# A change to a kernel

A Trainium2 kernel in Tile. Each change is traced through the code before it is run; then its result is given, and at the end why.

## The inputs

From the reference program:

~~~python
D_MODEL = 1024
BATCH = 1
SEQ = 1024
DEPTH = 1
DEC_BATCH = 8
DEC_SEQ = 4
PAST_LEN = 8192
PAGE_SIZE = 128
D_MIX = D_MODEL
D_POOL = D_MIX // 4
POOL_WINDOWS = (2, 4, 8, 16)
POOL_GROUPS = len(POOL_WINDOWS)
POOL_GC = D_POOL // POOL_GROUPS
POOL_PAST = max(POOL_WINDOWS) - 1
D_SCONV = (D_MIX - D_POOL) // 2
D_CCONV = D_MIX - D_POOL - D_SCONV
SCONV_K = 3
CCONV_K = 31
FFN_K = 3
D_FF = ((8 * D_MODEL // 3 + 127) // 128) * 128
D_IN = D_POOL + 3 * D_SCONV + 2 * D_CCONV
EPS = 1e-6
kernel_name = "hybrid_pool_shortconv_conformer_decoder_step"
_drawn_inputs = setup_inputs
def setup_inputs(seed: int = 0) -> dict:
    key = jax.random.key(seed)
    ks = iter(jax.random.split(key, 32))
    def nrm(shape, s):
        return jax.random.normal(next(ks), shape, jnp.float32) * s
    return {
        "x_prompt": nrm((BATCH, SEQ, D_MODEL), 1.0),
        "x_sample": nrm((DEC_BATCH, DEC_SEQ, D_MODEL), 1.0),
        "c_prompt": nrm((BATCH, D_MODEL), 1.0),
        "c_sample": nrm((DEC_BATCH, D_MODEL), 1.0),
        "state_pool": nrm((DEPTH, DEC_BATCH, POOL_PAST, D_POOL), 1.0),
        "state_sconv": nrm((DEPTH, DEC_BATCH, SCONV_K - 1, D_SCONV), 1.0),
        "state_cconv": nrm((DEPTH, DEC_BATCH, CCONV_K - 1, D_CCONV), 0.5),
        "state_ffn": nrm((DEPTH, DEC_BATCH, FFN_K - 1, 2 * D_FF), 1.0),
        "w_ada": nrm((DEPTH, D_MODEL, 6 * D_MODEL), 0.5 * D_MODEL ** -0.5),
        "b_ada": nrm((DEPTH, 6 * D_MODEL), 0.01),
        "g_mix_pre": 1.0 + nrm((DEPTH, D_MODEL), 0.05),
        "g_mix_post": 1.0 + nrm((DEPTH, D_MODEL), 0.05),
        "g_ffn_pre": 1.0 + nrm((DEPTH, D_MODEL), 0.05),
        "g_ffn_post": 1.0 + nrm((DEPTH, D_MODEL), 0.05),
        "w_in": nrm((DEPTH, D_MODEL, D_IN), D_MODEL ** -0.5),
        "pool_w": nrm((DEPTH, POOL_GROUPS, POOL_GC, POOL_GC), POOL_GC ** -0.5),
        "pool_scale": 1.0 + nrm((DEPTH, D_POOL), 0.1),
        "sconv_w": nrm((DEPTH, SCONV_K, D_SCONV), SCONV_K ** -0.5),
        "cconv_w": nrm((DEPTH, CCONV_K, D_CCONV), CCONV_K ** -0.5),
        "cconv_b": nrm((DEPTH, D_CCONV), 0.01),
        "cln_g": 1.0 + nrm((DEPTH, D_CCONV), 0.05),
        "cln_b": nrm((DEPTH, D_CCONV), 0.01),
        "w_out": nrm((DEPTH, D_MIX, D_MODEL), D_MIX ** -0.5),
        "w_up": nrm((DEPTH, D_MODEL, 2 * D_FF), D_MODEL ** -0.5),
        "ffn_conv_w": nrm((DEPTH, FFN_K, 2 * D_FF), FFN_K ** -0.5),
        "w_down": nrm((DEPTH, D_FF, D_MODEL), D_FF ** -0.5),
    }
def setup_inputs(seed=0):
    import zlib
    import numpy as np
    out = dict(_drawn_inputs(seed))
    spreads = {}
    factors = {'b_ada': 2.889,
     'g_mix_post': 3.58,
     'g_ffn_post': 3.922,
     'pool_scale': 3.739,
     'cconv_b': 8.0,
     'cln_g': 8.0,
     'cln_b': 60.472}
    for name, (base, spread) in spreads.items():
        noise = np.random.default_rng([zlib.crc32(name.encode()), seed]).standard_normal(out[name].shape)
        drawn = base * np.exp(spread * noise) if base else spread * noise
        out[name] = __import__('jax').numpy.asarray(drawn.astype(out[name].dtype))
    for name, factor in factors.items():
        out[name] = (out[name] * factor).astype(out[name].dtype)
    return out
~~~

## The kernel

This version passes the check below. Parts that the changes do not touch are left out, as marked.

~~~python
from contextlib import ExitStack
import numpy as np
import concourse.bass as bass
import concourse.tile as tile
from concourse import mybir
from concourse.masks import make_identity
from concourse._compat import with_exitstack
F32 = mybir.dt.float32
F32R = mybir.dt.float32r
AF = mybir.ActivationFunctionType
ALU = mybir.AluOpType
PSUM = bass.MemoryType.PSUM
P = 128
D = 1024
KT = D // P
NPR = 1024
NS, ST = 8, 4
T = NPR + NS * ST
CW = T // 3
NT = 9
FF = 2816
FT = FF // P
EPS = 1e-6
M_POOL, M_HB, M_BG, M_CG, M_AC, M_BC = 0, 2, 5, 8, 11, 14
POOL_W = (2, 4, 8, 16)
PP, SP_, CP = 15, 2, 30
# ... lines 27 to 30 left out
PAR_OFF = {}
_o = 0
for _n, _w in PAR_LAYOUT:
    PAR_OFF[_n] = (_o, _w)
    _o += _w
NPAR = _o
def tile_rows(i):
    return P if i < 8 else NS * ST
@with_exitstack
def body(ctx: ExitStack, tc: tile.TileContext, a, o):
    nc = tc.nc
    act, dve, pool, pe, sync = nc.scalar, nc.vector, nc.gpsimd, nc.tensor, nc.sync
    const = ctx.enter_context(tc.tile_pool(name="const", bufs=1))
    stream = ctx.enter_context(tc.tile_pool(name="stream", bufs=2))
    small = ctx.enter_context(tc.tile_pool(name="small", bufs=4))
    bd_cm = tc.tile_pool(name="bd", bufs=1, reuse_waits="tile")
# ... lines 47 to 49 left out
    par = const.tile([P, NPAR], F32, name="par")
    sync.dma_start(par, a["par"])
    def pr(name, i=None):
        off, w = PAR_OFF[name]
        return par[:, off:off + w] if i is None else par[:, off + i:off + i + 1]
    scT = const.tile([P, KT, 32], F32, name="scT")
    pool.memset(scT, 0.0)
    act.activation(scT[:, :, 0:9], cT, AF.Silu)
    ident = const.tile([P, P], F32, name="ident")
# ... lines 59 to 65 stand in the diff
    aT = [const.tile([P, KT, 9], F32, name=f"aT{i}") for i in range(2)]
    bT = [const.tile([P, KT, 9], F32, name=f"bT{i}") for i in range(2)]
    x1d = tc.dram_tile([T, D], F32, name="x1d")
# ... lines 69 to 74 stand in the diff
        raw = stream.tile([P, 1024], F32, name="raw")
        hi = stream.tile([P, 1024], F32R, name="whi")
        lo = stream.tile([P, 1024], F32R, name="wlo")
        if shape == 3:
            sync.dma_start(raw.rearrange("p (k m) -> p k m", m=P), src)
        else:
            sync.dma_start(raw, src)
        act.copy(hi, raw)
        dve.tensor_tensor(out=lo, in0=raw, in1=hi.bitcast(F32), op=ALU.subtract)
        if shape == 3:
            return hi.rearrange("p (k m) -> p k m", m=P), lo.rearrange("p (k m) -> p k m", m=P)
        return hi, lo
    def rstd_of(ss, rows, scale):
        ms = small.tile([P, 1], F32, name="ms")
        dve.tensor_scalar(out=ms[:rows], in0=ss[:rows], scalar1=scale, scalar2=EPS, op0=ALU.mult, op1=ALU.add)
        r = small.tile([P, 1], F32, name="rs")
        pool.tensor_tensor(out=r[:rows], in0=ms[:rows], in1=nhalf[:rows, 0:1], op=ALU.pow)
        return r
    def ada_chunk(wpool, blk, j):
# ... lines 94 to 96 left out
        ps = psb()
# ... lines 98 to 103 left out
        pt = psb()
        pe.transpose(pt[:, 0:P], ad, ident)
        pv = pt[:, 0:P].rearrange("p (g r) -> p g r", r=32)
        off = PAR_OFF[bname][0]
        bias = par[:, off + 4 * j:off + 4 * j + 4].unsqueeze(2).broadcast_to([P, 4, 9])
        goff = PAR_OFF[gname][0]
        gb = par[:, goff + 2 * j:goff + 2 * j + 2].unsqueeze(2).broadcast_to([P, 2, 9])
        dve.tensor_tensor(out=bT[blk][:, 2 * j:2 * j + 2, :], in0=pv[:, 0:2, 0:9], in1=bias[:, 0:2], op=ALU.add)
        tmp = wpool.tile([P, 2, 9], F32, name="adt")
        dve.tensor_tensor(out=tmp, in0=pv[:, 2:4, 0:9], in1=bias[:, 2:4], op=ALU.add)
        dve.scalar_tensor_tensor(out=aT[blk][:, 2 * j:2 * j + 2, :], in0=tmp, scalar=1.0, in1=gb,
                                 op0=ALU.add, op1=ALU.mult)
    hh = bd.tile([P, KT, T], F32R, name="hh")
# ... lines 117 to 172 stand in the diff
        return t.rearrange("p (c n) -> p c n", n=CW)
    def ps_parts(ps):
        return (ps[:, 0:2, 0:CW], ps[:, 2, 0:320], ps[:, 2, 320:CW].rearrange("p (s t) -> p s t", t=ST))
    def flat_parts(t):
        return (t[:, 0:704].rearrange("p (c n) -> p c n", n=CW), t[:, 704:NPR],
                t[:, NPR:T].rearrange("p (s t) -> p s t", t=ST))
    def ext_parts(e, past):
        w = past + ST
        return (e[:, past:past + 704].rearrange("p (c n) -> p c n", n=CW), e[:, past + 704:past + NPR],
                e[:, past + NPR:past + NPR + NS * w].rearrange("p (s w) -> p s w", w=w)[:, :, past:w])
    def ext_state(e, past):
        w = past + ST
        return e[:, past + NPR:past + NPR + NS * w].rearrange("p (s w) -> p s w", w=w)[:, :, 0:past]
    def ext_new(e, past):
        w = past + ST
        return e[:, NPR:NPR + 9 * w].rearrange("p (s w) -> p s w", w=w)[:, :, 0:past]
# ... lines 189 to 194 stand in the diff
            e = p1.tile([P, NPR + 9 * (CP + ST)], F32, name=f"cext{t}")
            pool.memset(e[:, 0:CP], 0.0)
            sync.dma_start(ext_state(e, CP), a["st_cc"][t])
            cext.append(e)
        sst = p1.tile([P, 3, NS, SP_], F32, name="sst")
        sync.dma_start(sst, a["st_sc"])
# ... lines 201 to 255 stand in the diff
            pool.memset(u[:, 0:PP], 0.0)
            sync.dma_start(ext_state(u, PP), a["st_p"][p])
            for d, s in zip(ext_parts(u, PP), ps_parts(ps)):
                act.copy(d, s)
# ... lines 260 to 265 stand in the diff
            allr = slice(0, 128)
            if p == 0:
                dbl(B, u, 1, 1, lo_)
                dbl(A, u, 1, 1, hi_)
                dbl(B, A, 2, 3, hi_)
                halves = ((lo_, B, 2), (hi_, B, 4))
            else:
                dbl(A, u, 1, 1, allr)
                dbl(B, A, 2, 3, allr)
                dbl(A, B, 4, 7, allr)
                dbl(B, A, 8, 15, hi_)
                halves = ((lo_, A, 8), (hi_, B, 16))
            pl = w1056()
            fo = PAR_OFF["pfix"][0] + 16 * p
            for rows, S, w in halves:
                dve.tensor_tensor(out=S[rows, PP:PP + 16], in0=S[rows, PP:PP + 16], in1=par[rows, fo:fo + 16], op=ALU.mult)
                dve.scalar_tensor_tensor(out=pl[rows, 0:NPR], in0=S[rows, PP:PP + NPR], scalar=1.0 / w,
# ... lines 283 to 313 stand in the diff
                ch = p1.tile([P, 2, 2048], F32, name="adaw")
                sync.dma_start(ch, a["adag"][c])
                for kk in range(2):
                    k = 2 * c + kk
                    for j in range(4):
                        pe.matmul(g[32 * j:32 * j + 32, :], lhsT=scT[:, k, :], rhs=ch[:, kk, 512 * j:512 * (j + 1)],
                                  start=(k == 0), stop=(k == KT - 1), tile_position=(0, 32 * j))
            gb = w1056()
# ... lines 322 to 364 stand in the diff
        Gs = wpool.tile([NS * ST, D], F32, name="Gs", bufs=1)
        sync.dma_start(G, gd[0:1, which * D:(which + 1) * D].broadcast_to([P, D]))
        sync.dma_start(Gs, gd[1:9, which * D:(which + 1) * D].unsqueeze(1).broadcast_to([NS, ST, D]))
        return G, Gs
    def y_split(wpool, src, k, g):
        hi = wpool.tile([P, 384], F32R, name="yhi", bufs=4)
        lo = wpool.tile([P, 384], F32R, name="ylo", bufs=4)
        n = 384 if g < 2 else 256
        s = src[:, k, 384 * g:384 * g + n]
# ... lines 374 to 381 left out
    def proj_k(ps, i, g, ys, wk, first, last):
        hi, lo = ys
        whi, wlo = wk
        cs = slice(P * (i - 3 * g), P * (i - 3 * g) + P)
        if i == 8:
            passes = ((hi, whi), (hi, wlo))
        else:
            passes = ((hi, whi), (lo, whi), (hi, wlo))
        for n, (s, w) in enumerate(passes):
            for c in range(2):
                pe.matmul(ps[:, c, :], lhsT=s[:, cs], rhs=w[:, 512 * c:512 * (c + 1)],
                          start=(first and n == 0), stop=(last and n == len(passes) - 1))
    def post(wpool, i, ps, G, Gs, xsrc):
        rows = tile_rows(i)
# ... lines 396 to 402 stand in the diff
            dve.tensor_tensor(out=t[0:32], in0=pf[0:32], in1=t[0:32], op=ALU.add)
            src, g = t[0:32], Gs
# ... lines 405 to 422 stand in the diff
                if k not in res:
                    hi = p2.tile([P, D], F32R, name=f"rh{k}", bufs=1)
                    lo = p2.tile([P, D], F32R, name=f"rl{k}", bufs=1)
                    raw = stream.tile([P, 1024], F32, name="raw")
                    sync.dma_start(raw, a["w_out"][k])
                    act.copy(hi, raw)
                    dve.tensor_tensor(out=lo, in0=raw, in1=hi.bitcast(F32), op=ALU.subtract)
                    res[k] = (hi, lo)
                return res[k]
# ... lines 432 to 486 stand in the diff
    with tc.tile_pool(name="p3", bufs=1, reuse_waits="tile") as p3:
        fst = p3.tile([P, 2 * FT, 9, 2], F32, name="fst")
        sync.dma_start(fst, a["st_f"])
        exts = []
        for i in range(2):
# ... lines 492 to 501 stand in the diff
            act.activation(acc[:, 0:1072], e[:, 2:1074], AF.Copy, scale=par[:, wo + 2:wo + 3])
            for k in (1, 0):
                dve.scalar_tensor_tensor(out=acc[:, 0:1072], in0=e[:, k:k + 1072], scalar=par[:, wo + k:wo + k + 1],
# ... lines 505 to 530 stand in the diff
    psB_cm.__exit__(None, None, None)
    psD = ctx.enter_context(tc.tile_pool(name="psD", bufs=4, space=PSUM, reuse_waits="tile"))
    p4 = ctx.enter_context(tc.tile_pool(name="p4", bufs=2, reuse_waits="tile"))
    G, Gs = load_gate(p4, 1)
    for g in range(3):
        tiles = (3 * g, 3 * g + 1, 3 * g + 2) if g < 2 else (8, 6, 7)
        pss = {}
        blocks = [(0, 1)] + [(k,) for k in range(2, FT - 2)] + [(FT - 2, FT - 1)]
        for blk in blocks:
            yw = [(k, y_split(p4, ff, k, g), split_stream(a["w_down"][k], 2)) for k in blk]
            for i in tiles:
                if i not in pss:
                    pss[i] = psD.tile([P, 2, 512], F32, name="psd")
                for k, ys, wk in yw:
# ... lines 545 to 551 stand in the diff
    "x": (T, D), "cT": (P, KT, 9), "par": (P, NPAR), "ada": (2, 4, P, KT, 512), "adag": (4, P, 2, 2048),
    "gateb": (P, 512), "gateg": (P, 512), "w_in": (17, P, KT, P), "w_out": (KT, P, D), "w_up": (2 * FT, P, KT, P),
    "w_down": (FT, P, D), "pw": (P, 2, P), "st_cc": (3, P, NS, CP), "st_sc": (P, 3, NS, SP_), "st_p": (2, P, NS, PP),
    "st_f": (P, 2 * FT, 9, 2),
}
OUTS = {
    "y": (T, D), "n_p": (2, P, 9, PP), "n_sc": (P, 3, 9, SP_), "n_cc": (3, P, 9, CP), "n_f": (P, 2 * FT, 9, 2),
}
# ... lines 560 to 562 left out
def lay_out(i):
# ... lines 564 to 581 left out
    par = {}
    for n, (s, q) in (("b1", (bs[0], bs[1])), ("b2", (bs[3], bs[4]))):
        par[n] = np.stack([feat(s).reshape(P, 4, 2), feat(q).reshape(P, 4, 2)], 2).reshape(P, 16)
# ... lines 585 to 599 left out
    pw = np.zeros((P, 2, P), f32)
# ... lines 601 to 627 left out
    pp, sp = state(res["out_n_p"], True, PP)
    psc, ssc = state(res["out_n_sc"], False, SP_)
    pcc, scc = state(res["out_n_cc"], True, CP)
    pf, sf = state(res["out_n_f"], False, 2)
    return (y[None, 0:NPR], y[NPR:].reshape(NS, ST, D), pp, psc, pcc, pf, sp, ssc, scc, sf)
~~~

## The check

Each version is built for the chip and then run in the instruction-level simulator with its race detector on. The run must end, and the outputs must be finite and agree with the reference within bounds. A version can fail by a data race, a semaphore race, a deadlock, NaN or inf, wrong values, a read of memory that it has not written, or a refusal by the build. The simulator fills memory that was never written with NaN and refuses most reads of bytes that still belong to an earlier tile. Tile gives a tile its slot at its first write; tiles of one tag take their slots in the order in which the code first writes them, while other ready work may be reordered; a deadlock over slots is found when the kernel is built. The race detector takes semaphore waits and drains, with what follows from them, as order. Queue order serves between TensorE's matmuls and transposes, except in the row-tile case below; on another engine it does not order a compute instruction's write after an earlier compute instruction's read, whatever the distance. It also counts as data races, when nothing orders them, two engines on one PSUM bank and 32-partition quadrant, reads included; two matmuls from different row tiles of one tiling mode into one bank and quadrant; and two Pool instructions in which different Q7 cores both read or both write the same 16 partitions, the cores being counted from each operand's start partition. A wait on an engine's compute instruction covers its earlier compute instructions. Most reads of SBUF or PSUM bytes last written under another tensor's name are refused, padding included.

## Change 1, to the kernel above

~~~diff
--- before.py
+++ after.py
@@ -59,7 +59,7 @@
     make_identity(nc, ident)
     ones = const.tile([P, P], F32, name="ones")
     dve.memset(ones, 1.0 / 384.0)
-    one1 = const.tile([1, P], F32, name="one1")
+    one1 = const.tile([P, P], F32, name="one1")
     dve.memset(one1, 1.0)
     nhalf = const.tile([P, 11], F32, name="nhalf")
     dve.memset(nhalf, -0.5)
@@ -69,6 +69,11 @@
     gd = tc.dram_tile([9, 2048], F32, name="gd")
     psB_cm = tc.tile_pool(name="psB", bufs=2, space=PSUM)
     psB = psB_cm.__enter__()
+    psA_cm = tc.tile_pool(name="psA", bufs=2, space=PSUM, reuse_waits="tile")
+    psA = psA_cm.__enter__()
+    ctx.enter_context(tc.manual_schedule(engines={mybir.EngineType.PE}))
+    def psa():
+        return psA.tile([P, 3, 512], F32, name="psa")
     def psb():
         return psB.tile([P, 512], F32, name="psb")
     def split_stream(src, shape):
@@ -117,56 +122,63 @@
     hl = bd.tile([P, KT, T], F32R, name="hl")
     ya_cm = tc.tile_pool(name="ya", bufs=1, side="right")
     ya = ya_cm.__enter__()
+    lnp_cm = tc.tile_pool(name="lnp", bufs=1, side="right")
+    lnp = lnp_cm.__enter__()
     yb = ya.tile([P, KT, T], F32, name="yb")
-    with tc.tile_pool(name="p0", bufs=2) as p0:
-        for i in range(NT):
-            rows = tile_rows(i)
-            xt = p0.tile([P, D], F32, name="xt", bufs=3)
-            sync.dma_start(xt[:rows], a["x"][i * P:i * P + rows, :])
-            junk = p0.tile([P, D], F32, name="junk", bufs=1)
-            ss = small.tile([P, 1], F32, name="ss")
-            act.activation(junk[:rows], xt[:rows], AF.Square, accum_out=ss[:rows])
-            r = rstd_of(ss, rows, 1.0 / D)
-            xn = p0.tile([P, D], F32, name="xn")
-            dve.tensor_scalar(out=xn[:rows], in0=xt[:rows], scalar1=r[:rows], scalar2=None, op0=ALU.mult)
-            for q in range(2):
-                pt = psb()
-                pv = pt.rearrange("p (k n) -> p k n", n=P)[:, :, 0:rows]
-                for kk in range(4):
-                    k = 4 * q + kk
-                    pe.transpose(pv[:, kk, :], xn[:rows, k * P:(k + 1) * P], ident[:rows, :rows])
-                dst = yb[:, 4 * q:4 * q + 4, i * P:i * P + rows]
-                if q == 0:
-                    act.copy(dst, pv)
-                else:
-                    dve.tensor_copy(dst, pv)
-        for j in range(4):
-            ada_chunk(p0, 0, j)
-            for k in (2 * j, 2 * j + 1):
-                dve.tensor_scalar(out=yb[:, k, 0:NPR], in0=yb[:, k, 0:NPR], scalar1=aT[0][:, k, 0:1],
-                                  scalar2=bT[0][:, k, 0:1], op0=ALU.mult, op1=ALU.add)
-            sv = yb[:, 2 * j:2 * j + 2, NPR:T].rearrange("p k (s t) -> p k s t", t=ST)
-            for op, m in ((ALU.mult, aT[0]), (ALU.add, bT[0])):
-                mb = m[:, 2 * j:2 * j + 2, 1:9].unsqueeze(3).broadcast_to([P, 2, NS, ST])
-                dve.tensor_tensor(out=sv, in0=sv, in1=mb, op=op)
-            for k in (2 * j, 2 * j + 1):
-                act.copy(hh[:, k, :], yb[:, k, :])
-                dve.tensor_tensor(out=hl[:, k, :], in0=yb[:, k, :], in1=hh[:, k, :].bitcast(F32), op=ALU.subtract)
-    psA_cm = tc.tile_pool(name="psA", bufs=2, space=PSUM, reuse_waits="tile")
-    psA = psA_cm.__enter__()
-    def psa():
-        return psA.tile([P, 3, 512], F32, name="psa")
-    def mm_k(ps, hi, lo, k, nk, ah, al, cs=(0, 1, 2)):
-        for n, (w, h) in enumerate(((hi, ah), (hi, al), (lo, ah))):
+    p0_cm = tc.tile_pool(name="p0", bufs=2)
+    p0 = p0_cm.__enter__()
+    for i in range(NT):
+        rows = tile_rows(i)
+        xt = p0.tile([P, D], F32, name="xt", bufs=3)
+        sync.dma_start(xt[:rows], a["x"][i * P:i * P + rows, :])
+        junk = p0.tile([P, D], F32, name="junk", bufs=1)
+        ss = small.tile([P, 1], F32, name="ss")
+        act.activation(junk[:rows], xt[:rows], AF.Square, accum_out=ss[:rows])
+        r = rstd_of(ss, rows, 1.0 / D)
+        xn = p0.tile([P, D], F32, name="xn")
+        dve.tensor_scalar(out=xn[:rows], in0=xt[:rows], scalar1=r[:rows], scalar2=None, op0=ALU.mult)
+        for q in range(2):
+            pt = psb()
+            pv = pt.rearrange("p (k n) -> p k n", n=P)[:, :, 0:rows]
+            for kk in range(4):
+                k = 4 * q + kk
+                pe.transpose(pv[:, kk, :], xn[:rows, k * P:(k + 1) * P], ident[:rows, :rows])
+            dst = yb[:, 4 * q:4 * q + 4, i * P:i * P + rows]
+            if q == 0:
+                act.copy(dst, pv)
+            else:
+                dve.tensor_copy(dst, pv)
+    def make_h(j):
+        for k in (2 * j, 2 * j + 1):
+            dve.tensor_scalar(out=yb[:, k, 0:NPR], in0=yb[:, k, 0:NPR], scalar1=aT[0][:, k, 0:1],
+                              scalar2=bT[0][:, k, 0:1], op0=ALU.mult, op1=ALU.add)
+        sv = yb[:, 2 * j:2 * j + 2, NPR:T].rearrange("p k (s t) -> p k s t", t=ST)
+        for op, m in ((ALU.mult, aT[0]), (ALU.add, bT[0])):
+            mb = m[:, 2 * j:2 * j + 2, 1:9].unsqueeze(3).broadcast_to([P, 2, NS, ST])
+            dve.tensor_tensor(out=sv, in0=sv, in1=mb, op=op)
+        for k in (2 * j, 2 * j + 1):
+            act.copy(hh[:, k, :], yb[:, k, :])
+            dve.tensor_tensor(out=hl[:, k, :], in0=yb[:, k, :], in1=hh[:, k, :].bitcast(F32), op=ALU.subtract)
+    def mm_k(ps, w, k, ah, al, cs=(0, 1, 2)):
+        hi, lo = w
+        for n, (wt, h) in enumerate(((hi, ah), (hi, al), (lo, ah))):
             for c in cs:
-                pe.matmul(ps[:, c, 0:CW], lhsT=w[:, k, :], rhs=h[:, k, c * CW:(c + 1) * CW],
-                          start=(k == 0 and n == 0), stop=(k == nk - 1 and n == 2))
-    def mm_tile(src):
-        hi, lo = split_stream(src, 3)
-        ps = psa()
-        for k in range(KT):
-            mm_k(ps, hi, lo, k, KT, hh, hl)
-        return ps
+                pe.matmul(ps[:, c, 0:CW], lhsT=wt[:, k, :], rhs=h[:, k, c * CW:(c + 1) * CW],
+                          start=(k == 0 and n == 0), stop=(k == KT - 1 and n == 2))
+    ada_chunk(p0, 0, 0)
+    make_h(0)
+    w_b, w_a = split_stream(a["w_in"][M_BC], 3), split_stream(a["w_in"][M_AC], 3)
+    ps_b, ps_a = psa(), psa()
+    for j in range(1, 4):
+        ada_chunk(p0, 0, j)
+        make_h(j)
+        for k in (2 * j - 2, 2 * j - 1):
+            mm_k(ps_b, w_b, k, hh, hl)
+            mm_k(ps_a, w_a, k, hh, hl)
+    for ps, w in ((ps_b, w_b), (ps_a, w_a)):
+        for k in (6, 7):
+            mm_k(ps, w, k, hh, hl)
+    p0_cm.__exit__(None, None, None)
     def flat(ps):
         return ps[:, :, 0:CW]
     def v3(t):
@@ -189,6 +201,43 @@
     def acc_parts(t):
         v = t[:, 1026:1026 + 48].rearrange("p (s w) -> p s w", w=6) if t.shape[1] >= 1074 else None
         return (t[:, 0:704].rearrange("p (c n) -> p c n", n=CW), t[:, 704:NPR], v[:, :, 0:ST])
+    sq_rows = lnp.tile([P, CW], F32, name="row")
+    rs_rows = lnp.tile([P, CW], F32, name="row2")
+    def ln_mean():
+        for c in range(3):
+            yv = yb[:, 5:8, c * CW:(c + 1) * CW]
+            pm = psb()
+            for j in range(3):
+                pe.matmul(pm[:, 0:CW], lhsT=ones, rhs=yv[:, j, :], start=(j == 0), stop=(j == 2))
+            dve.tensor_tensor(out=yv, in0=yv, in1=pm[:, 0:CW].unsqueeze(1).broadcast_to([P, 3, CW]), op=ALU.subtract)
+    def ln_var():
+        pv = psb()
+        for c in range(3):
+            rw = slice(32 * c, 32 * c + 1)
+            for j in range(3):
+                sq = lnp.tile([P, CW], F32, name="sq", bufs=2)
+                act.activation(sq, yb[:, 5 + j, c * CW:(c + 1) * CW], AF.Square)
+                pe.matmul(pv[rw, 0:CW], lhsT=ones[:, 0:1], rhs=sq, start=(j == 0), stop=(j == 2), tile_position=(0, 32 * c))
+        for c in range(3):
+            rw = slice(32 * c, 32 * c + 1)
+            act.copy(sq_rows[rw, :], pv[rw, 0:CW])
+            vt = small.tile([32, 11], F32, name="vt")
+            sync.dma_start(vt, sq_rows[rw, :])
+            dve.tensor_scalar(out=vt, in0=vt, scalar1=EPS, scalar2=None, op0=ALU.add)
+            rt = small.tile([32, 11], F32, name="rt")
+            pool.tensor_tensor(out=rt, in0=vt, in1=nhalf[0:32, :], op=ALU.pow)
+            sync.dma_start(rs_rows[rw, :], rt)
+    def ln_apply():
+        for c in range(3):
+            yv = yb[:, 5:8, c * CW:(c + 1) * CW]
+            rw = slice(32 * c, 32 * c + 1)
+            pr_ = psb()
+            pe.matmul(pr_[:, 0:CW], lhsT=one1[rw, :], rhs=rs_rows[rw, :], start=True, stop=True, tile_position=(32 * c, 0))
+            dve.tensor_tensor(out=yv, in0=yv, in1=pr_[:, 0:CW].unsqueeze(1).broadcast_to([P, 3, CW]), op=ALU.mult)
+            for j in range(3):
+                act.activation(yv[:, j, :], yv[:, j, :], AF.Silu, scale=pr("clg", j), bias=pr("clb", j))
+    man_cm = tc.manual_schedule(engines={mybir.EngineType.DVE, mybir.EngineType.Activation})
+    man_cm.__enter__()
     with tc.tile_pool(name="p1", bufs=1, reuse_waits="tile") as p1:
         cext = []
         for t in range(3):
@@ -201,55 +250,43 @@
         pw = p1.tile([P, 2, P], F32, name="pw")
         sync.dma_start(pw, a["pw"])
         nsc = p1.tile([P, 3, 9, SP_], F32, name="nsc")
+        cscr = p1.tile([P, 992], F32, name="cscr")
         def w1056():
             return p1.tile([P, T], F32, name="w1056", bufs=3)
         def glu(t, ps_b, ps_a):
             sg = w1056()
             act.activation(v3(sg), flat(ps_b), AF.Sigmoid)
+            yield
             for d, s, g in zip(ext_parts(cext[t], CP), ps_parts(ps_a), flat_parts(sg)):
                 dve.tensor_tensor(out=d, in0=s, in1=g, op=ALU.mult)
+            y, off = yb[:, 5 + t, :], PAR_OFF["cw"][0] + 31 * t
+            act.activation(y[:, 0:NPR], cext[t][:, 0:NPR], AF.Identity, scale=par[:, off:off + 1], bias=pr("cb", t))
             sync.dma_start(o["n_cc"][t], ext_new(cext[t], CP))
+            yield
         def conv31(t):
             e, y = cext[t], yb[:, 5 + t, :]
             off = PAR_OFF["cw"][0] + 31 * t
-            act.activation(y[:, 0:NPR], e[:, 0:NPR], AF.Identity, scale=par[:, off:off + 1], bias=pr("cb", t))
+            ev = e[:, CP + NPR:CP + NPR + NS * 34].rearrange("p (s w) -> p s w", w=34)
+            scr = cscr[:, 0:992].rearrange("p (s t k) -> p s t k", t=ST, k=31)
+            wb = par[:, off:off + 31].unsqueeze(1).broadcast_to([P, NS, 31])
+            for u in range(ST):
+                dve.tensor_tensor(out=scr[:, :, u, :], in0=ev[:, :, u:u + 31], in1=wb, op=ALU.mult)
+            yield
+            ys = y[:, NPR:T]
+            dve.tensor_reduce(out=ys.rearrange("p (s t) -> p s t", t=ST), in_=scr, op=ALU.add, axis=mybir.AxisListType.X)
+            dve.tensor_scalar(out=ys, in0=ys, scalar1=pr("cb", t), scalar2=None, op0=ALU.add)
+            yield
             for k in range(1, 31):
                 dve.scalar_tensor_tensor(out=y[:, 0:NPR], in0=e[:, k:k + NPR], scalar=par[:, off + k:off + k + 1],
                                          in1=y[:, 0:NPR], op0=ALU.mult, op1=ALU.add)
-            ev = e[:, CP + NPR:CP + NPR + NS * 34].rearrange("p (s w) -> p s w", w=34)
-            scr = w1056()[:, 0:992].rearrange("p (s t k) -> p s t k", t=ST, k=31)
-            wb = par[:, off:off + 31].unsqueeze(1).broadcast_to([P, NS, 31])
-            for u in range(ST):
-                dve.tensor_tensor(out=scr[:, :, u, :], in0=ev[:, :, u:u + 31], in1=wb, op=ALU.mult)
-            ys = y[:, NPR:T]
-            dve.tensor_reduce(out=ys.rearrange("p (s t) -> p s t", t=ST), in_=scr, op=ALU.add, axis=mybir.AxisListType.X)
-            dve.tensor_scalar(out=ys, in0=ys, scalar1=pr("cb", t), scalar2=None, op0=ALU.add)
-        def layernorm():
-            for c in range(3):
-                yv = yb[:, 5:8, c * CW:(c + 1) * CW]
-                pm = psb()
-                for j in range(3):
-                    pe.matmul(pm[:, 0:CW], lhsT=ones, rhs=yv[:, j, :], start=(j == 0), stop=(j == 2))
-                dve.tensor_tensor(out=yv, in0=yv, in1=pm[:, 0:CW].unsqueeze(1).broadcast_to([P, 3, CW]), op=ALU.subtract)
-                sq = v3(w1056())
-                act.activation(sq, yv, AF.Square)
-                pvv = psb()
-                for j in range(3):
-                    pe.matmul(pvv[0:1, 0:CW], lhsT=ones[:, 0:1], rhs=sq[:, j, :], start=(j == 0), stop=(j == 2))
-                row = p1.tile([1, CW], F32, name="row", bufs=2)
-                act.copy(row, pvv[0:1, 0:CW])
-                vt = small.tile([32, 11], F32, name="vt")
-                sync.dma_start(vt, row)
-                dve.tensor_scalar(out=vt, in0=vt, scalar1=EPS, scalar2=None, op0=ALU.add)
-                rt = small.tile([32, 11], F32, name="rt")
-                pool.tensor_tensor(out=rt, in0=vt, in1=nhalf[0:32, :], op=ALU.pow)
-                row2 = p1.tile([1, CW], F32, name="row2", bufs=2)
-                sync.dma_start(row2, rt)
-                pr_ = psb()
-                pe.matmul(pr_[:, 0:CW], lhsT=one1, rhs=row2, start=True, stop=True)
-                dve.tensor_tensor(out=yv, in0=yv, in1=pr_[:, 0:CW].unsqueeze(1).broadcast_to([P, 3, CW]), op=ALU.mult)
-                for j in range(3):
-                    act.activation(yv[:, j, :], yv[:, j, :], AF.Silu, scale=pr("clg", j), bias=pr("clb", j))
+                yield
+        convs = []
+        def fill(n):
+            while n > 0 and convs:
+                if next(convs[0], 0) == 0:
+                    convs.pop(0)
+                else:
+                    n -= 1
         def pool_tile(p, ps):
             L = PP + NPR + NS * (PP + ST)
             u = p1.tile([P, L + ST], F32, name="pu")
@@ -260,6 +297,7 @@
             sync.dma_start(o["n_p"][p], ext_new(u, PP))
             A = p1.tile([P, L], F32, name="pA")
             B = p1.tile([P, L], F32, name="pB")
+            fill(1)
             def dbl(dst, src, s, f, rows):
                 dve.tensor_tensor(out=dst[rows, f:L], in0=src[rows, f:L], in1=src[rows, f - s:L - s], op=ALU.add)
             lo_, hi_ = slice(0, 64), slice(64, 128)
@@ -283,31 +321,12 @@
                                          in1=u[rows, PP:PP + NPR], op0=ALU.mult, op1=ALU.subtract)
                 dve.scalar_tensor_tensor(out=flat_parts(pl)[2][rows], in0=ext_parts(S, PP)[2][rows], scalar=1.0 / w,
                                          in1=ext_parts(u, PP)[2][rows], op0=ALU.mult, op1=ALU.subtract)
-            for c in range(3):
-                pp = psb()
-                pe.matmul(pp[:, 0:CW], lhsT=pw[:, p, :], rhs=pl[:, c * CW:(c + 1) * CW], start=True, stop=True)
-                act.activation(yb[:, p, c * CW:(c + 1) * CW], pp[:, 0:CW], AF.Copy, scale=pr("psc", p))
-        def conv3(e, w_off, acc):
-            act.activation(acc[:, 0:1072], e[:, 2:1074], AF.Copy, scale=par[:, w_off + 2:w_off + 3])
-            for k in (1, 0):
-                dve.scalar_tensor_tensor(out=acc[:, 0:1072], in0=e[:, k:k + 1072], scalar=par[:, w_off + k:w_off + k + 1],
-                                         in1=acc[:, 0:1072], op0=ALU.mult, op1=ALU.add)
-        def sconv(t, ps_h, get_cg, get_bg):
-            hb = w1056()
-            act.copy(v3(hb), flat(ps_h))
-            z = p1.tile([P, 1078], F32, name="zext", bufs=2)
-            pool.memset(z[:, 0:2], 0.0)
-            act.copy(ext_state(z, SP_), sst[:, t])
-            ps_c = get_cg()
-            for d, s, g in zip(ext_parts(z, SP_), ps_parts(ps_c), flat_parts(hb)):
-                dve.tensor_tensor(out=d, in0=s, in1=g, op=ALU.mult)
-            acc = p1.tile([P, 1074], F32, name="sacc")
-            conv3(z, PAR_OFF["sw"][0] + 3 * t, acc)
-            dve.tensor_copy(nsc[:, t], ext_new(z, SP_))
-            ps_b = get_bg()
-            for d, s, g in zip(flat_parts(yb[:, 2 + t, :]), ps_parts(ps_b), acc_parts(acc)):
-                dve.tensor_tensor(out=d, in0=s, in1=g, op=ALU.mult)
-        gps = None
+            def project():
+                for c in range(3):
+                    pp = psb()
+                    pe.matmul(pp[:, 0:CW], lhsT=pw[:, p, :], rhs=pl[:, c * CW:(c + 1) * CW], start=True, stop=True)
+                    act.activation(yb[:, p, c * CW:(c + 1) * CW], pp[:, 0:CW], AF.Copy, scale=pr("psc", p))
+            return project
         def gates():
             g = psb()
             for c in range(4):
@@ -322,43 +341,125 @@
             gg = w1056()
             sync.dma_start(gb[:, 0:512], a["gateb"])
             sync.dma_start(gg[:, 0:512], a["gateg"])
-            dve.tensor_tensor(out=gb[:, 0:512], in0=g, in1=gb[:, 0:512], op=ALU.add)
-            dve.tensor_tensor(out=gb[:, 0:512], in0=gb[:, 0:512], in1=gg[:, 0:512], op=ALU.mult)
-            for j in range(4):
-                sync.dma_start(gd[:, 512 * j:512 * (j + 1)], gb[32 * j:32 * j + 9, 0:512])
-        def w_in(m):
-            return mm_tile(a["w_in"][m])
-        (bh, bl), (ah_, al_) = split_stream(a["w_in"][M_BC], 3), split_stream(a["w_in"][M_AC], 3)
-        ps_b, ps_a = psa(), psa()
-        for k in range(6):
-            mm_k(ps_b, bh, bl, k, KT, hh, hl)
-            mm_k(ps_a, ah_, al_, k, KT, hh, hl)
-        for k in (6, 7):
-            mm_k(ps_b, bh, bl, k, KT, hh, hl)
-        for k in (6, 7):
-            mm_k(ps_a, ah_, al_, k, KT, hh, hl)
-        BG = -100000
-        glu(0, ps_b, ps_a)
-        with tc.high_priority(offset=BG):
-            conv31(0)
-        for t in (1, 2):
-            ps_b = w_in(M_BC + t)
-            ps_a = w_in(M_AC + t)
-            glu(t, ps_b, ps_a)
-            with tc.high_priority(offset=BG):
-                conv31(t)
-        with tc.high_priority(offset=BG):
-            layernorm()
+            def out():
+                dve.tensor_tensor(out=gb[:, 0:512], in0=g, in1=gb[:, 0:512], op=ALU.add)
+                dve.tensor_tensor(out=gb[:, 0:512], in0=gb[:, 0:512], in1=gg[:, 0:512], op=ALU.mult)
+                for j in range(4):
+                    sync.dma_start(gd[:, 512 * j:512 * (j + 1)], gb[32 * j:32 * j + 9, 0:512])
+            return out
+        seq = [M_BC + 1, M_AC + 1, M_BC + 2, M_AC + 2, M_POOL, M_POOL + 1]
+        for t in range(3):
+            seq += [M_HB + t, M_CG + t, M_BG + t]
+        ws, pss = {}, {"a": ps_a, "b": ps_b}
+        def prep(n):
+            if n < len(seq):
+                ws[n] = split_stream(a["w_in"][seq[n]], 3)
+        def mm(n):
+            pss[n] = psa()
+            for k in range(KT):
+                mm_k(pss[n], ws[n], k, hh, hl)
+        sc = {}
+        def hb(t, ps):
+            b = w1056()
+            act.copy(v3(b), flat(ps))
+            z = p1.tile([P, 1078], F32, name="zext")
+            pool.memset(z[:, 0:2], 0.0)
+            act.copy(ext_state(z, SP_), sst[:, t])
+            sc[t] = (b, z)
+        def cg(t, ps):
+            b, z = sc[t]
+            for d, s, g in zip(ext_parts(z, SP_), ps_parts(ps), flat_parts(b)):
+                dve.tensor_tensor(out=d, in0=s, in1=g, op=ALU.mult)
+            acc = p1.tile([P, 1074], F32, name="sacc")
+            wo = PAR_OFF["sw"][0] + 3 * t
+            act.activation(acc[:, 0:1072], z[:, 2:1074], AF.Copy, scale=par[:, wo + 2:wo + 3])
+            fill(2)
+            for k in (1, 0):
+                dve.scalar_tensor_tensor(out=acc[:, 0:1072], in0=z[:, k:k + 1072], scalar=par[:, wo + k:wo + k + 1],
+                                         in1=acc[:, 0:1072], op0=ALU.mult, op1=ALU.add)
+            dve.tensor_copy(nsc[:, t], ext_new(z, SP_))
+            sc[t] = acc
+        def bg(t, ps):
+            for d, s, g in zip(flat_parts(yb[:, 2 + t, :]), ps_parts(ps), acc_parts(sc[t])):
+                dve.tensor_tensor(out=d, in0=s, in1=g, op=ALU.mult)
+        prep(0)
+        g0 = glu(0, ps_b, ps_a)
+        next(g0)
+        prep(1)
+        mm(0)
+        next(g0)
+        convs.append(conv31(0))
+        fill(4)
+        mm(1)
         ada_chunk(p1, 1, 0)
+        g1 = glu(1, pss[0], pss[1])
+        next(g1)
+        prep(2)
+        fill(9)
+        mm(2)
+        next(g1)
+        convs.append(conv31(1))
+        prep(3)
+        fill(7)
+        mm(3)
         ada_chunk(p1, 1, 1)
-        pool_tile(0, w_in(M_POOL))
+        g2 = glu(2, pss[2], pss[3])
+        next(g2)
+        prep(4)
+        fill(9)
+        mm(4)
+        next(g2)
+        convs.append(conv31(2))
+        prep(5)
+        fill(6)
+        mm(5)
         ada_chunk(p1, 1, 2)
+        pj0 = pool_tile(0, pss[4])
+        prep(6)
+        fill(4)
+        mm(6)
         ada_chunk(p1, 1, 3)
-        pool_tile(1, w_in(M_POOL + 1))
-        gates()
-        for t in range(3):
-            sconv(t, w_in(M_HB + t), lambda: w_in(M_CG + t), lambda: w_in(M_BG + t))
+        pj1 = pool_tile(1, pss[5])
+        prep(7)
+        fill(1)
+        pj0()
+        mm(7)
+        g_out = gates()
+        hb(0, pss[6])
+        prep(8)
+        fill(13)
+        pj1()
+        mm(8)
+        cg(0, pss[7])
+        prep(9)
+        fill(3)
+        mm(9)
+        bg(0, pss[8])
+        g_out()
+        prep(10)
+        fill(5)
+        mm(10)
+        hb(1, pss[9])
+        prep(11)
+        fill(8)
+        mm(11)
+        cg(1, pss[10])
+        prep(12)
+        fill(3)
+        mm(12)
+        bg(1, pss[11])
+        prep(13)
+        fill(6)
+        mm(13)
+        hb(2, pss[12])
+        prep(14)
+        fill(8)
+        mm(14)
+        cg(2, pss[13])
+        fill(999)
+        bg(2, pss[14])
         sync.dma_start(o["n_sc"], nsc)
+    man_cm.__exit__(None, None, None)
     psA_cm.__exit__(None, None, None)
     def load_gate(wpool, which):
         G = wpool.tile([P, D], F32, name="G", bufs=1)
@@ -396,7 +497,6 @@
         pf = ps.rearrange("p c n -> p (c n)")
         xt = wpool.tile([P, D], F32, name="px")
         sync.dma_start(xt[:rows], xsrc[i * P:i * P + rows, :])
-        junk = wpool.tile([P, D], F32, name="pj", bufs=1)
         t = wpool.tile([P, D], F32, name="pt")
         if i == 8:
             act.copy(t[0:32], pf[32:64])
@@ -405,18 +505,18 @@
         else:
             src, g = pf, G
         ss = small.tile([P, 1], F32, name="ss")
-        act.activation(junk[:rows], src, AF.Square, accum_out=ss[:rows])
+        act.activation(pf[:rows] if i == 8 else t, src, AF.Square, accum_out=ss[:rows])
         r = rstd_of(ss, rows, 1.0 / D)
         dve.scalar_tensor_tensor(out=t[:rows], in0=src, scalar=r[:rows], in1=g[:rows], op0=ALU.mult, op1=ALU.mult)
         dve.tensor_tensor(out=t[:rows], in0=t[:rows], in1=xt[:rows], op=ALU.add)
-        return xt, junk, t
+        return xt, t
     psC_cm = tc.tile_pool(name="psC", bufs=3, space=PSUM, reuse_waits="tile")
     psC = psC_cm.__enter__()
     hh2 = bd.tile([P, KT, T], F32R, name="hh")
     hl2 = bd.tile([P, KT, T], F32R, name="hl")
     with tc.tile_pool(name="p2", bufs=2, reuse_waits="tile") as p2:
         G, Gs = load_gate(p2, 0)
-        RES = (1, 0, 4, 3)
+        RES = (5, 6, 7)
         res = {}
         def w_get(k):
             if k in RES:
@@ -432,55 +532,90 @@
             return split_stream(a["w_out"][k], 2)
         def finish(i, ps):
             rows = tile_rows(i)
-            xt, junk, t = post(p2, i, ps, G, Gs, a["x"])
+            xt, t = post(p2, i, ps, G, Gs, a["x"])
             sync.dma_start(x1d[i * P:i * P + rows, :], t[:rows])
             ss = small.tile([P, 1], F32, name="ss")
-            act.activation(junk[:rows], t[:rows], AF.Square, accum_out=ss[:rows])
+            act.activation(xt[:rows], t[:rows], AF.Square, accum_out=ss[:rows])
             r = rstd_of(ss, rows, 1.0 / D)
             dve.tensor_scalar(out=xt[:rows], in0=t[:rows], scalar1=r[:rows], scalar2=None, op0=ALU.mult)
-            h2 = p2.tile([P, KT, P], F32, name="h2f", bufs=1)
-            for q in range(2):
-                pt = psb()
-                pv = pt.rearrange("p (k n) -> p k n", n=P)[:, :, 0:rows]
-                for kk in range(4):
-                    k = 4 * q + kk
-                    pe.transpose(pv[:, kk, :], xt[:rows, k * P:(k + 1) * P], ident[:rows, :rows])
-                if i < 8:
+            def back():
+                h2 = p2.tile([P, KT, P], F32, name="h2f", bufs=1)
+                for q in range(2):
+                    pt = psb()
+                    pv = pt.rearrange("p (k n) -> p k n", n=P)[:, :, 0:rows]
                     for kk in range(4):
                         k = 4 * q + kk
-                        sa, sb = aT[1][:, k, 0:1], bT[1][:, k, 0:1]
-                        if kk % 2 == 0:
-                            dve.tensor_scalar(out=h2[:, k, :], in0=pv[:, kk, :], scalar1=sa, scalar2=sb,
-                                              op0=ALU.mult, op1=ALU.add)
-                        else:
-                            act.activation(h2[:, k, :], pv[:, kk, :], AF.Identity, scale=sa, bias=sb)
-                else:
-                    hv = h2[:, 4 * q:4 * q + 4, 0:32].rearrange("p k (s t) -> p k s t", t=ST)
-                    sv = pv.rearrange("p k (s t) -> p k s t", t=ST)
-                    ma = aT[1][:, 4 * q:4 * q + 4, 1:9].unsqueeze(3).broadcast_to([P, 4, NS, ST])
-                    mb = bT[1][:, 4 * q:4 * q + 4, 1:9].unsqueeze(3).broadcast_to([P, 4, NS, ST])
-                    dve.tensor_tensor(out=hv, in0=sv, in1=ma, op=ALU.mult)
-                    dve.tensor_tensor(out=hv, in0=hv, in1=mb, op=ALU.add)
-            dh = hh2[:, :, i * P:i * P + rows]
-            act.copy(dh, h2[:, :, 0:rows])
-            dve.tensor_tensor(out=hl2[:, :, i * P:i * P + rows], in0=h2[:, :, 0:rows], in1=dh.bitcast(F32),
-                              op=ALU.subtract)
-        orders = ([0, 1, 2, 5, 6, 7, 4, 3], [0, 1, 2, 5, 6, 7, 4, 3], [0, 1, 2, 5, 6, 7, 4, 3])
+                        pe.transpose(pv[:, kk, :], xt[:rows, k * P:(k + 1) * P], ident[:rows, :rows])
+                    if i < 8:
+                        for kk in range(4):
+                            k = 4 * q + kk
+                            sa, sb = aT[1][:, k, 0:1], bT[1][:, k, 0:1]
+                            if kk % 2 == 0:
+                                dve.tensor_scalar(out=h2[:, k, :], in0=pv[:, kk, :], scalar1=sa, scalar2=sb,
+                                                  op0=ALU.mult, op1=ALU.add)
+                            else:
+                                act.activation(h2[:, k, :], pv[:, kk, :], AF.Identity, scale=sa, bias=sb)
+                    else:
+                        hv = h2[:, 4 * q:4 * q + 4, 0:32].rearrange("p k (s t) -> p k s t", t=ST)
+                        sv = pv.rearrange("p k (s t) -> p k s t", t=ST)
+                        ma = aT[1][:, 4 * q:4 * q + 4, 1:9].unsqueeze(3).broadcast_to([P, 4, NS, ST])
+                        mb = bT[1][:, 4 * q:4 * q + 4, 1:9].unsqueeze(3).broadcast_to([P, 4, NS, ST])
+                        dve.tensor_tensor(out=hv, in0=sv, in1=ma, op=ALU.mult)
+                        dve.tensor_tensor(out=hv, in0=hv, in1=mb, op=ALU.add)
+                dh = hh2[:, :, i * P:i * P + rows]
+                act.copy(dh, h2[:, :, 0:rows])
+                dve.tensor_tensor(out=hl2[:, :, i * P:i * P + rows], in0=h2[:, :, 0:rows], in1=dh.bitcast(F32),
+                                  op=ALU.subtract)
+            return back
+        def mm_up(ps, w, k, cs, sub=None):
+            hi, lo = w
+            for n, (wt, h) in enumerate(((hi, hh2), (hi, hl2), (lo, hh2))):
+                for c in cs:
+                    pe.matmul(ps[:, c if sub is None else sub, 0:CW], lhsT=wt[:, k, :], rhs=h[:, k, c * CW:(c + 1) * CW],
+                              start=(k == 0 and n == 0), stop=(k == KT - 1 and n == 2))
+        backs = []
         for g in range(3):
             tiles = (3 * g, 3 * g + 1, 3 * g + 2) if g < 2 else (8, 6, 7)
-            od = orders[g]
-            pss = {i: psC.tile([P, 2, 512], F32, name="psc") for i in tiles}
-            for blk in ((od[0:2], od[2:3], od[3:4], od[4:5], od[5:6], od[6:8])):
+            if g == 0:
+                blocks = ((0,), (1,), (2,), (3,), (4,), (5,), (6, 7))
+            else:
+                blocks = ((5, 0), (1,), (2,), (3,), (4,), (6, 7))
+            pss, nxt = {}, []
+            for bi, blk in enumerate(blocks):
                 yw = [(k, y_split(p2, yb, k, g), w_get(k)) for k in blk]
                 for i in tiles:
+                    if bi == 0:
+                        pss[i] = psC.tile([P, 2, 512], F32, name="psc")
                     for k, ys, wk in yw:
-                        proj_k(pss[i], i, g, ys, wk, k == od[0], k == od[-1])
-                    if blk[-1] == od[-1]:
-                        finish(i, pss[i])
-    psC_cm.__exit__(None, None, None)
+                        proj_k(pss[i], i, g, ys, wk, k == blocks[0][0], k == blocks[-1][-1])
+                    if bi == 0 and backs:
+                        backs.pop(0)()
+                    if bi == len(blocks) - 1:
+                        nxt.append(finish(i, pss[i]))
+                if g == 0 and bi == 0:
+                    ln_mean()
+                if g == 0 and bi == 1:
+                    ln_var()
+                if g == 0 and bi == 4:
+                    ln_apply()
+            backs = nxt
+        ws = [split_stream(a["w_up"][m], 3) for m in (0, FT)]
+        up0 = []
+        for w in ws:
+            ps = psC.tile([P, 2, 512], F32, name="psc")
+            for k in range(KT):
+                mm_up(ps, w, k, (0, 1))
+                if k in (3, 7) and backs:
+                    backs.pop(0)()
+            up0.append(ps)
+        up0c = []
+        for w in ws:
+            ps = psb()
+            for k in range(KT):
+                mm_up(ps.unsqueeze(1), w, k, (2,), 0)
+            up0c.append(ps)
+    lnp_cm.__exit__(None, None, None)
     ya_cm.__exit__(None, None, None)
-    psA_cm = tc.tile_pool(name="psA2", bufs=2, space=PSUM, reuse_waits="tile")
-    psA = psA_cm.__enter__()
     fe_cm = tc.tile_pool(name="fe", bufs=1, side="right", reuse_waits="tile")
     fe = fe_cm.__enter__()
     ff = fe.tile([P, FT, T], F32, name="ff")
@@ -492,10 +627,10 @@
             e = p3.tile([P, 1078], F32, name=f"fext{i}")
             pool.memset(e[:, 0:2], 0.0)
             exts.append(e)
-        def up_half(m, ps):
+        def up_half(m, ps, parts=None):
             e = exts[0 if m < FT else 1]
             dve.tensor_copy(ext_state(e, 2), fst[:, m, 1:9, :])
-            for d, s in zip(ext_parts(e, 2), ps_parts(ps)):
+            for d, s in zip(ext_parts(e, 2), parts or ps_parts(ps)):
                 act.copy(d, s)
             acc = p3.tile([P, 1074], F32, name="facc", bufs=2)
             wo = PAR_OFF["fw"][0] + 3 * m
@@ -505,26 +640,28 @@
                                          in1=acc[:, 0:1072], op0=ALU.mult, op1=ALU.add)
             dve.tensor_copy(fst[:, m], ext_new(e, 2))
             return acc
-        ws = [split_stream(a["w_up"][m], 3) for m in (0, FT)]
-        pss = [psa(), psa()]
-        for w, ps in zip(ws, pss):
+        def up_mm(m):
+            w = split_stream(a["w_up"][m], 3)
+            ps = psA.tile([P, 3, 512], F32, name="psa")
             for k in range(KT):
-                mm_k(ps, w[0], w[1], k, KT, hh2, hl2, (0, 1))
-        for w, ps in zip(ws, pss):
-            for k in range(KT):
-                mm_k(ps, w[0], w[1], k, KT, hh2, hl2, (2,))
-        def up_mm(m):
-            hi, lo = split_stream(a["w_up"][m], 3)
-            ps = psa()
-            for k in range(KT):
-                mm_k(ps, hi, lo, k, KT, hh2, hl2)
+                mm_k(ps, w, k, hh2, hl2)
             return ps
-        for i in range(FT):
-            ga = up_half(i, pss[0] if i == 0 else up_mm(i))
-            act.activation(ga[:, 0:1072], ga[:, 0:1072], AF.Silu)
-            va = up_half(i + FT, pss[1] if i == 0 else up_mm(i + FT))
+        def parts0(n):
+            c = up0c[n]
+            return (up0[n][:, :, 0:CW], c[:, 0:320], c[:, 320:CW].rearrange("p (s t) -> p s t", t=ST))
+        def gated(i, ga, va):
             dve.tensor_tensor(out=ff[:, i, 0:NPR], in0=ga[:, 0:NPR], in1=va[:, 0:NPR], op=ALU.mult)
             dve.tensor_tensor(out=flat_parts(ff[:, i, :])[2], in0=acc_parts(ga)[2], in1=acc_parts(va)[2], op=ALU.mult)
+        ga = up_half(0, None, parts0(0))
+        act.activation(ga[:, 0:1072], ga[:, 0:1072], AF.Silu)
+        gated(0, ga, up_half(FT, None, parts0(1)))
+        psC_cm.__exit__(None, None, None)
+        psA_cm = tc.tile_pool(name="psA2", bufs=2, space=PSUM, reuse_waits="tile")
+        psA = psA_cm.__enter__()
+        for i in range(1, FT):
+            ga = up_half(i, up_mm(i))
+            act.activation(ga[:, 0:1072], ga[:, 0:1072], AF.Silu)
+            gated(i, ga, up_half(i + FT, up_mm(i + FT)))
         sync.dma_start(o["n_f"], fst)
     psA_cm.__exit__(None, None, None)
     bd_cm.__exit__(None, None, None)
@@ -545,7 +682,7 @@
                     proj_k(pss[i], i, g, ys, wk, k == 0, k == FT - 1)
                 if blk[-1] == FT - 1:
                     rows = tile_rows(i)
-                    xt, junk, t = post(p4, i, pss[i], G, Gs, x1d)
+                    xt, t = post(p4, i, pss[i], G, Gs, x1d)
                     sync.dma_start(o["y"][i * P:i * P + rows, :], t[:rows])
     fe_cm.__exit__(None, None, None)
 INS = {
~~~

### Trace

1. The hunks, in order.
- `one1` grows from [1, P] to [P, P].
- `psA` (2 bufs of 3 banks) opens beside `psB` (2 bufs of 1 bank). PE goes under `manual_schedule` for the rest of the kernel.
- Pool `lnp` is added on the right side. `p0` is opened by hand, and w_in for M_BC and M_AC moves among the ada chunks.
- `ln_mean`, `ln_var` and `ln_apply` replace `layernorm`, with row tiles at partitions 0, 32 and 64. DVE and Activation go under `man_cm` for all of `p1`.
- `conv31` becomes a generator with its own `cscr`. `pool_tile` returns `project`, `gates` returns `out`, and the order of p1 is written out. `zext` drops to 1 buf.
- `post` and `finish` lose `junk`. RES becomes (5, 6, 7), block orders change, and transposes move into `back`.
- The first w_up pair goes to `psC` and `psb`; `psA2` opens later.

2. PSUM banks: psA takes 2 x 3 = 6 and psB takes 2, making 8. After `psA_cm.__exit__`, psC takes 3 x 2 = 6 beside psB. psA2 opens after `psC_cm.__exit__`. Eight banks each time.

3. SBUF growth. `lnp` holds row, row2 and two sq, 4 x 1408 = 5632 bytes. In p1, `cscr` adds 3968, one `zext` (4312) goes, and two row and two row2 buffers (5632) go. Before padding, p1 with lnp is therefore 344 bytes smaller. `one1` widens in partitions only, which the allocator reserved anyway. p2 loses a resident pair (8192) and `pj` (4096).

4. First phase. Do `w_b` and `w_a` block anything? They take both stream slots. No printed line of `ada_chunk` asks for a stream tile (some are left out). Chunks j=1..3 run k=0,1, then 2,3, then 4,5, and the tail runs 6,7. The start flag is at k=0, n=0 and stop at k=7, n=2. `make_h(j)` writes k=2j and 2j+1 before those are read. This closes.

5. The psA rotation under fixed orders. `mm(0)` needs ps_b's slot, freed by the sigmoid in the first `next(g0)`. `mm(1)` needs ps_a's, freed by the products in the second `next(g0)`. `mm(4)` follows the sigmoid on pss[2], and `mm(6)` follows the `act.copy(d, s)` of `pool_tile(0, pss[4])`. Each release stands earlier in the ACT or DVE order. Stream slots: `prep(2)` waits on `mm(0)`, already issued on PE. These close.

6. The w1056 tag has `bufs=3`. Tiles in order of first write:
- sg0, sg1, sg2 from the glus;
- pl0 in `pool_tile(0)`;
- pl1 in `pool_tile(1)`;
- gb and gg in `gates()`, by DMA;
- hb0, hb1, hb2.
conv31's scratch no longer uses the tag. pl0 takes sg0's slot, pl1 takes sg1's, gb takes sg2's, and gg takes pl0's, because `pj0()` precedes `gates()`. Every release so far stands earlier in the text.

7. The next one is hb0, at `hb(0, pss[6])`: `b = w1056()`, `act.copy(v3(b), flat(ps))`. Who is alive?
- gb and gg are both read by `out`, called as `g_out()` after `bg(0, pss[8])`.
- pl1 is read by the `project` matmuls of `pj1()`, which stands after `hb(0, ...)`, `prep(8)` and `fill(13)`.
All three slots are taken, so the ACT copy into hb0 waits for either pl1's last reader or for gb/gg to be used.

8. Can PE finish pl1's reads alone? PE's order is mm(7), the gates matmuls, the three pj1 matmuls, mm(8). Each pj1 matmul opens `pp = psb()`. psB has 2 slots, and `g` from `gates()` holds one until `g_out()` reads it on DVE. So pp for c=0 takes the other slot, and pp for c=1 needs a slot. That slot comes back only after `act.activation(yb[:, p, ...], pp[:, 0:CW], ...)` for c=0.

9. Can ACT run that activation before the copy into hb0? `man_cm` covers Activation, so ACT keeps the order in the code: the hb0 copy, the zext state copy, prep(8)'s `act.copy(hi, raw)`, then the pj1 activations. The Trainium skill also gives ScalarE a strict FIFO queue. ACT's hb0 copy waits for PE's pj1 c=2 matmul. That is behind c=1, which waits for ACT's c=0 activation, which is behind the hb0 copy. This is a cycle.

10. Is there another exit? Could `g_out()` free g, gb and gg first? Its DVE operations come after `cg(0, pss[7])` in the manual DVE order. `cg` multiplies by b, which is hb0, so it too waits for the copy. Even were g not holding a psB slot, three pp tiles over two slots would need at least one ACT activation before c=2. Could hb0 take its slot before gg? The tag's tiles are first written in code order, and both gate DMAs stand earlier. No exit is left.

11. Layernorm, briefly. `ln_var` writes quadrants 0, 1, 2 of one bank by column tiles, each with its own start, and copies only rows 0, 32 and 64. `rs_rows[rw, :]` is written by DMA on exactly the row that the matmul reads, and `one1` is set on all 128 partitions. The three row tiles of `ln_apply` write separate psb tiles; c=2 reuses a bank only after DVE read its former tile. No race is seen.

12. Projections. Group 0 takes k=0..4 before `ln_apply`'s output is needed, and k=5, 6, 7 come after it. Groups 1 and 2 take 5,0,1,2,3,4,6,7, with first = 5 and last = 7. Square outputs go to `t`, or to `pf[:rows]` in PSUM as fp32, which ScalarE may write. Sound.

13. Weighing. The races, spaces and flags examined close. The cycle of steps 7 to 10 holds on every schedule that keeps the manual orders, and it involves slots, so the build should meet it before any simulation. The forecast is a deadlock, found as Tile allocates the w1056 slot for hb0.

Verdict before the run: it deadlocks (chance of passing: 7 in 100).

### Result

The version deadlocked.

~~~text
DeadlockException: Deadlock detected!
Tile zext_1969 (needed by I-1970, InstMemset from kernel.py::366) is waiting for a slot of tag 'zext' (without tag= or offset=, a tile's tag is its name) of pool 'p1' (bufs=1); all of that tag's slots are held by zext_1675.
Tile w1056_1673 (needed by I-1674, InstTensorCopy from kernel.py::364) is waiting for a slot of tag 'w1056' (without tag= or offset=, a tile's tag is its name) of pool 'p1' (bufs=3); all of that tag's slots are held by w1056_1532, w1056_1669, w1056_1670.
Tile raw_1880 (needed by I-1883, InstDMACopy from kernel.py::84) is waiting for a slot of tag 'raw' (without tag= or offset=, a tile's tag is its name) of pool 'stream' (bufs=2); all of that tag's slots are held by raw_1678, raw_1789.
Tile psb_1700 (needed by I-1701, InstMatmult from kernel.py::327) is waiting for a slot of tag 'psb' (without tag= or offset=, a tile's tag is its name) of pool 'psB' (bufs=2); all of that tag's slots are held by psb_1628, psb_1697.
If the tiles on a line above must be live at the same time, raise bufs= for their tag or give some of them another tag.
  line 757, in kernel: with tile.TileContext(nc) as tc:
~~~

## Trying a fix

Steps 7 to 10 found this fault. `w1056_1673` is hb0; its holders are pl1 (`w1056_1532`), gb and gg (1669, 1670). `psb_1700` is the second `pp` of `pj1()`. Calling `pj1()` before `hb(0, pss[6])` frees pl1 first, without a fourth buffer of 4224 bytes.

~~~diff
--- before.py
+++ after.py
@@ -426,8 +426,8 @@
         mm(7)
         g_out = gates()
+        pj1()
         hb(0, pss[6])
         prep(8)
         fill(13)
-        pj1()
         mm(8)
         cg(0, pss[7])
~~~

The three `pp` tiles rotate through the psB slot that `g` leaves, each freed by an activation now ahead of the hb0 copy. PE then finishes reading pl1, and hb0 takes its slot. `mm(8)` follows that copy; hb1 can take hb0's slot after `cg(0, pss[7])`. No space is added. The remaining risk is a fault hidden behind the build failure, chiefly the late `back` calls with two `px` buffers, which by count should close. Chance of passing: 80 in 100.

The patched version passed the check.

The run confirms that the reordered calls remove the deadlock and that no second fault was hidden behind it in the check; the patched version was not run on a chip. The patch cures the fault and keeps the change. It gives up one placement: on ACT, the hb0 copy and `prep(8)`'s copy now stand behind the three activations of `pj1()`.

## Why change 1 failed

The rule comes from the code and the message: with fixed engine orders, no first write to a full tag may wait on work that stands behind it on its own engine. Before the change, `pool_tile` issued its projection itself and `gates()` finished its own reads, both ahead of the `sconv` calls. The last readers of `pl`, `gb` and `gg` thus stood before the write of `hb`, and ACT was not under a manual order.

On a chip. The build stops while the instructions are being ordered, so no program exists and nothing reaches a chip.

The trace in hindsight. The forecast was right. Steps 7 to 9 decided it: the three holders of `w1056`, the psB slot kept by `g`, and ACT's fixed order. Step 10's claim that "three pp tiles over two slots" need an ACT activation first also holds, so the cycle did not depend on `g` alone. The numbers recount: step 3's 5632 + 3968 against 4312 + 5632 gives 344 bytes less before padding, and step 2's banks give eight each time. Step 4 leaned on left-out lines of `ada_chunk`, as it said. Step 12 listed the places of the Square outputs incompletely: the one in `finish` goes to `xt[:rows]`, which the scaled `t` overwrites afterwards. The patched version keeps the code of steps 11 and 12, and it passed in the simulator. The trace named no second fault, and the run showed none.

To carry over. When a change fixes the order of one or more engines by hand, list for each first write to a full tag who holds its slots, and check that at least one holder's last reader, with the PSUM slots that reader needs, depends neither on the waiting write nor on work placed behind it on its own engine. One such holder is enough: in the patched version `gb` and `gg` are still held until after `cg(0, pss[7])`, and hb0 takes the slot of pl1.
